# A change to a kernel

A Trainium2 kernel in raw Bass. Each change is traced through the code before it is run; then its result is given, and at the end why.

## The inputs

From the reference program:

~~~python
D_MODEL = 1024
BATCH = 1
SEQ = 512
DEPTH = 1
SSD_EXPAND = 2
D_INNER = SSD_EXPAND * D_MODEL
SSD_HEAD_DIM = 64
SSD_HEADS = D_INNER // SSD_HEAD_DIM
SSD_GROUPS = 8
SSD_STATE = 128
SSD_CONV = 5
SSD_CHUNK = 128
CONV_DIM = D_INNER + 2 * SSD_GROUPS * SSD_STATE
ATTN_HEAD_DIM = 64
ATTN_Q_HEADS = D_MODEL // ATTN_HEAD_DIM
ATTN_KV_HEADS = 4
ATTN_WIDTH = ATTN_Q_HEADS * ATTN_HEAD_DIM
KV_WIDTH = ATTN_KV_HEADS * ATTN_HEAD_DIM
WINDOW = 128
BLOCK = 128
N_BUCKETS = 32
MAX_DISTANCE = 128
D_FF = 4 * D_MODEL
EPS = 1e-6
IN_SPLITS = (D_INNER, CONV_DIM, 2 * SSD_HEADS, ATTN_WIDTH, KV_WIDTH, KV_WIDTH, 2 * D_MODEL)
N_IN = sum(IN_SPLITS)
N_MEM = 256
MIX_WIDTH = D_MODEL
M_HEADS = 4
M_WIDTH = MIX_WIDTH // 2
M_DV = M_WIDTH // M_HEADS
M_DK = M_DV // 2
CONV_K = 4
CHUNK = 64
F_BIAS_LO = 3.0
F_BIAS_HI = 6.0
A_HEADS = 4
A_DV = 128
A_WIDTH = A_HEADS * A_DV
Q_LORA = 256
KV_LORA = 128
NOPE_DIM = 128
ROPE_DIM = 64
A_QK = NOPE_DIM + ROPE_DIM
ROPE_THETA = 10000.0
X_HEADS = 4
def setup_inputs(seed=0):
    out = dict(first_inputs(seed))
    for name, value in second_inputs(seed + 1).items():
        if name != "x":
            out[name + "_2"] = value
    return out
def setup_inputs(seed=0):
    import zlib
    import numpy as np
    out = dict(_drawn_inputs(seed))
    spreads = {}
    factors = {'d_skip': 2.787,
     'attn_sink': 8.0,
     'norm_mix_g_2': 4.614,
     'conv_b_2': 7.895,
     'b_igate_2': 64.0,
     'm_out_g_2': 8.0,
     'cq_norm_g_2': 8.0,
     'ckv_norm_g_2': 6.325,
     'qk_norm_q_2': 8.0,
     'qk_norm_k_2': 8.0,
     'a_out_g_2': 7.409,
     'norm_x_g_2': 8.0,
     'norm_mem_g_2': 8.0,
     'xq_norm_g_2': 8.0,
     'xk_norm_g_2': 8.0,
     'norm_ffn_g_2': 4.51}
    for name, (base, spread) in spreads.items():
        noise = np.random.default_rng([zlib.crc32(name.encode()), seed]).standard_normal(out[name].shape)
        drawn = base * np.exp(spread * noise) if base else spread * noise
        out[name] = __import__('jax').numpy.asarray(drawn.astype(out[name].dtype))
    for name, factor in factors.items():
        out[name] = (out[name] * factor).astype(out[name].dtype)
    return out
~~~

## The kernel

This version passes the check below. Parts that the changes do not touch are left out, as marked.

~~~python
from contextlib import ExitStack
import numpy as np
import concourse.bass as bass
from concourse import mybir
F32 = mybir.dt.float32
F32R = mybir.dt.float32r
I32 = mybir.dt.int32
ALU = mybir.AluOpType
ACT = mybir.ActivationFunctionType
AX = mybir.AxisListType
P = 128
S = 512
T = S // P
D = 1024
DB = D // P
EPS = 1e-6
NEG = -1e30
D_INNER, GROUPS, STATE, HEADS, HD = 2048, 8, 128, 32, 64
R = HEADS // GROUPS
# ... lines 20 to 36 left out
ARENA = 10240
PIECES = 4
def build_program(nc, io, out):
    ctx = ExitStack()
    with ctx:
        def sb(name, shape, dt=F32):
            return ctx.enter_context(nc.sbuf_tensor(name, shape, dt))
        semaphores = {}
        def sem(name):
            if name not in semaphores:
                semaphores[name] = ctx.enter_context(nc.semaphore(name))
            return semaphores[name]
        table = sb("rel_table", [P, 16])
        warm = sb("warm", [P, 1])
        one = sb("one", [P, 1])
        lstat = sb("latent_stats", [P, 64])
        ident = sb("ident", [P, P])
# ... lines 54 to 59 stand in the diff
        h_hi = sb("h_hi", [P, DB, S], F32R)
        h_lo = sb("h_lo", [P, DB, S], F32R)
        with nc.sbuf_tensor("a_free_hi", [P, 16, S], F32) as a_free_hi, nc.sbuf_tensor("a_free_lo", [P, 16, S], F32) as a_free_lo:
            pass
# ... lines 64 to 75 stand in the diff
        mem_dram = nc.dram_tensor("mem_features_saved", [P, DB * N_MEM], F32)
        def A(off, n):
            return arena[:, off:off + n]
# ... lines 79 to 169 left out
        class Linear:
            made = []
# ... lines 172 to 184 left out
        def column_panels(w, c0, n, width=256):
# ... lines 186 to 198 left out
        L_ssd = []
# ... lines 200 to 280 left out
        def dve_link(ins):
            steps["dve"] += 1
            ins.then_inc(dve_steps, 1)
            nc.vector.wait_ge(dve_steps, steps["dve"])
        def counted(semaphore, before):
            return lambda k: (semaphore, before + k + 1)
        def pe_panel(pe, L, i, j0, X, koff=0, ntok=S, only=None, ready=None, ks=None):
# ... lines 288 to 293 left out
            for j, off in enumerate(L.offs):
# ... lines 295 to 297 left out
                bank = banks[(L.b0 + j0 * L.nb + j) % 4]
# ... lines 299 to 310 left out
        def pe_panel_rows(pe, L, i, X, ready, koff=0):
# ... lines 312 to 326 left out
        def pe_panel_with_root(pe, L, i):
            pe_panel(pe, L, i, i, h_x, only=0)
            root_sum_pe(pe)
# ... lines 330 to 336 stand in the diff
            pe.wait_ge(split_ready, L.p0 + i + 1)
            for j in range(T // 2):
                if only is not None and j != only:
                    continue
# ... lines 341 to 346 stand in the diff
                        for n, (a, b) in enumerate(((xh, wh), (xl, wh), (xh, wl))):
                            mm = pe.matmul(banks[blk % 4][:, t * width:(t + 1) * width], a[:, k, tok], b,
                                           start=(k == 0 and n == 0), stop=(k == L.kb - 1 and n == 2))
                mm.then_inc(acc_ready, 1)
        def pe_linear(pe, L, X, koff=0, ntok=S, ready=None):
# ... lines 352 to 360 left out
        def acc(L, b, p0=0, p1=P, n=S):
# ... lines 362 to 364 left out
        def preload(act, func):
# ... lines 366 to 368 left out
            act.activation(warm[:], one[:], func).then_inc(warmed, 1)
        h_x = (h_hi, h_lo)
# ... lines 371 to 374 left out
        def pe_to_features(pe, src, tiles, nb, ring=banks[4:8], ready=None, first=0):
# ... lines 376 to 385 left out
        def act_to_features(act, dst, d0, nb, gain, tiles, ring=banks[4:8], first=0):
# ... lines 387 to 393 left out
        def dve_to_features(dve, dst, d0, nb, gain, tiles, ring=banks[4:8], first=0):
# ... lines 395 to 420 left out
        def dve_row_stats(dve, n, width, per=1):
# ... lines 422 to 428 left out
            dve.tensor_scalar(var[:, 0:n], src, 1.0 / width, EPS, ALU.mult, ALU.add).then_inc(rs_var, 1)
# ... lines 430 to 500 left out
        def unscaled_act(act, gain, ready, dst=h_x, slow=False):
            for b in range(DB):
                act.wait_ge(*ready(b))
                act.activation(dst[0][:, b, :], xT[:, b, :], ACT.Copy, scale=colv(gain, b)).then_inc(nx_hi, 1)
# ... lines 505 to 513 left out
        def unscaled_dve(dve, gain, b, dst=h_x):
            dve.wait_ge(nx_hi, nx_n["hd"] + 1)
            nx_n["hd"] += 1
            dve.scalar_tensor_tensor(dst[1][:, b, :], xT[:, b, :], colv(gain, b), dst[0][:, b, :].bitcast(F32), ALU.mult, ALU.subtract).then_inc(nx_lo, 1)
# ... lines 518 to 521 left out
        def residual_dve(dve, L, dst, gain, beside=None):
# ... lines 523 to 559 left out
        def start_pe(pe):
            pe.wait_ge(x_scaled, T)
            for b in range(DB + 1):
                if b < DB:
                    pe_to_features(pe, XIN, T, b + 1, first=b)
                if b:
                    pe_panel(pe, L_dt, 0, 0, h_x, ready=counted(tp_free, 0), ks=range(b - 1, b))
        def start_act(act):
            preload(act, ACT.Sqrt)
            act_row_stats(act, [(XIN[:, t, :], XSQUARE[:, t, :]) for t in range(T)], T, x_landed)
        def start_scale_act(act):
# ... lines 571 to 576 stand in the diff
            for t in range(2):
                dve.tensor_scalar(XIN[:, t, :], XIN[:, t, :], rstd[:, t:t + 1], None, ALU.mult).then_inc(x_scaled, 1)
            dve.wait_ge(cols_ready, 1)
            dve_to_features(dve, h_x, 0, DB, gain_of("pre_mix"), T)
# ... lines 581 to 600 left out
        def act_evac(act, L, dst):
            for b in range(L.n * L.nb):
                act.wait_ge(acc_ready, L.b0 + b + 1)
                act.activation(dst(b), acc(L, b), ACT.Copy).then_inc(acc_free, 1)
        o = 0
        DTA = A(o, 256); o += 256
        ADT = A(o, 256); o += 256
        OUTD = A(o, 256); o += 256
# ... lines 609 to 615 stand in the diff
        d_c_h = "p (d c h) -> p d c h"
        def dt_stage_pe(pe):
            ssd_block_pe(pe, 0, 0)
# ... lines 619 to 621 left out
            mm.then_inc(dt_pe, 1)
            pe.wait_ge(cols_ready, 2)
            ssd_block_pe(pe, 0, 1)
            ssd_block_pe(pe, 0, 2)
            pe.wait_ge(dt_dve, 3)
            adt = ADT.rearrange(c_h, c=T)
            for n, m in enumerate((m_le[:], m_ge[:], m_gt[:].bitcast(F32), m_lt[:].bitcast(F32))):
# ... lines 629 to 634 stand in the diff
            act.activation(tmps[7][:, 0:64], colv("a_log", 0, 64), ACT.Exp).then_inc(dt_act, 1)
            act.wait_ge(dt_dve, 1)
            act.activation(tmps[2], tmps[1], ACT.Exp).then_inc(dt_act, 1)
            act.wait_ge(dt_dve, 2)
            act.activation(tmps[4], tmps[3], ACT.Ln).then_inc(dt_act, 1)
            act.wait_ge(dt_pe, 2)
            act.activation(OUTD, banks[5][:, 0:256], ACT.Exp).then_inc(dt_act, 1)
            act.activation(STW, banks[5][:, 256:512], ACT.Exp).then_inc(dt_act, 1)
# ... lines 643 to 646 left out
            act.drain().then_inc(dt_act, 1)
# ... lines 648 to 655 left out
        def dt_stage_dve(dve):
            v, nab, e, u, lnu, d1, m, ea = tmps
            dve.wait_ge(cols_ready, 2)
            dve.wait_ge(dt_pe, 1)
            bias = colv("dt_bias", 0, 64).unsqueeze(1).broadcast_to([P, T, 64])
            dve_link(dve.tensor_tensor(v.rearrange(c_h, c=T), banks[4][:, 0:256].rearrange(c_h, c=T), bias, ALU.add))
            dve.scalar_tensor_tensor(nab, v, -1.0, v, ALU.mult, ALU.min).then_inc(dt_dve, 1)
            dve.wait_ge(dt_act, 2)
            dve.tensor_scalar(u, e, 1.0, None, ALU.add).then_inc(dt_dve, 1)
            dve.wait_ge(dt_act, 3)
            dve.wait_ge(dt_dve, 2)
            softplus_tail(dve, e, u, lnu, d1, m, nab)
            dve_link(dve.scalar_tensor_tensor(DTA, v, 0.0, nab, ALU.max, ALU.add))
# ... lines 669 to 678 stand in the diff
            for d in range(2):
                dve.tensor_tensor(stw[:, d], stw[:, d], dtv[:, :, d, :], ALU.mult)
        PB = [A(SSD_O, 3072).rearrange("p (b s) -> p b s", b=6), A(SSD_O + 3072, 3072).rearrange("p (b s) -> p b s", b=6)]
# ... lines 682 to 692 stand in the diff
        XTOK = [last2[0].rearrange(t_f, t=T), xa[:, 0:1024].rearrange(t_f, t=T)]
        ZTOK = [last2[1].rearrange(t_f, t=T), xa[:, 1024:2048].rearrange(t_f, t=T)]
# ... lines 695 to 698 left out
        def both_states(n):
            return HS[:, n:6 - n:5 - 2 * n, :]
# ... lines 701 to 707 stand in the diff
        hp = "p (h f) -> p h f"
        def head(ap, d, c, g):
            return ap.rearrange(d_c_h, d=2, c=T)[:, d, c, g * R:(g + 1) * R]
        def head_c(ap, d, c, g):
            return ap.rearrange(c_h, c=T)[:, c, d * 32 + g * R:d * 32 + (g + 1) * R]
        def over(ap, n):
            return ap.unsqueeze(2).broadcast_to([P, R, n])
        def masked(m):
            return m[:].unsqueeze(1).broadcast_to([P, R, P])
        def ssd_block(L3, b):
            return L3[b // 2], b % 2
        def conv_center_act(act, g, b):
            L, j = ssd_block(L_ssd[g], b)
            cb = conv_column(g, b)
            act.wait_ge(acc_ready, L.b0 + j + 1)
            act.activation(PB[g % 2][:, b, :], acc(L, j), ACT.Identity, scale=colv(f"conv_w{CONV // 2}", cb),
                           bias=colv("conv_b", cb)).then_inc(conv_raw, 1)
        def conv_column(g, b):
            return (16 + g, 24 + g, 2 * g, 2 * g + 1)[b]
        def conv_dve(dve, g, b):
            L, j = ssd_block(L_ssd[g], b)
            src, dst = acc(L, j), PB[g % 2][:, b, :]
            dve.wait_ge(conv_raw, 4 * g + b + 1)
            mid = CONV // 2
            others = [k for k in range(CONV) if k != mid]
            for k in others:
                s = k - mid
                lo, hi = max(0, -s), S - max(0, s)
                ins = dve.scalar_tensor_tensor(dst[:, lo:hi], src[:, lo + s:hi + s], colv(f"conv_w{k}", conv_column(g, b)), dst[:, lo:hi],
                                               ALU.mult, ALU.add)
                if k != others[-1]:
                    dve_link(ins)
            ins.then_inc(acc_free, 1)
        def conv_act(act, g, b):
            L, j = ssd_block(L_ssd[g], b)
            dst = PB[g % 2][:, b, :]
            if b < 4:
                act.wait_ge(acc_free, L.b0 + j + 1)
                act.activation(dst, dst, ACT.Silu).then_inc(conv_done, 1)
# ... lines 747 to 749 left out
        TOK = ((0, 4), (2, 7), (3, 5))
        def tok_pe(pe, g, which):
            for n in which:
                b, bank = TOK[n]
                pe.wait_ge(conv_done, 4 * g + b + 1)
                if g and n < 2:
                    pe.wait_ge(w2_done, 4 * g)
# ... lines 757 to 761 left out
        def tok_act(act, g, which):
            x_ = XTOK[g % 2]
            dsts = (btok, x_[:, :, 0:128], x_[:, :, 128:256])
            for n in which:
                b, bank = TOK[n]
                act.wait_ge(gt_ready, 3 * g + n + 1)
                act.activation(dsts[n], banks[bank][:].rearrange(t_f, t=T), ACT.Copy).then_inc(gt_done, 1)
# ... lines 769 to 783 left out
        def states_pe(pe, g):
            pe.wait_ge(gt_done, 3 * g + 3)
            pe.wait_ge(xw_done, g + 1)
            for n in range(3):
                for d in range(2):
                    mm = pe.matmul(STATE_BANK[n][:, d * 256:(d + 1) * 256], btok[:, chunk_of(d, n), :], state(d, n), start=True, stop=True)
# ... lines 790 to 795 stand in the diff
                    dve.tensor_copy(both_states(0), src).then_inc(st_done, 1)
                    continue
                dve.wait_ge(st_done, 3 * g + n)
                kept = CHD[:, n, :, g * R:(g + 1) * R].unsqueeze(3).broadcast_to([P, 2, R, HD])
# ... lines 800 to 822 stand in the diff
            u = 4 * g + c
            pe.wait_ge(st_done, 3 * g + 3)
# ... lines 825 to 833 left out
            pe.wait_ge(w2_done, u + 1)
            for h in range(R):
# ... lines 836 to 844 stand in the diff
        def chunk_steps_pool(pool, g, c):
# ... lines 846 to 875 stand in the diff
            dve.wait_ge(df_exp, u + 1)
            dve.wait_ge(df_ready, 2 * u + 2)
            cb = banks[7][:, 0:128].unsqueeze(1).broadcast_to([P, R, P])
            dve_link(dve.tensor_tensor(banks[4][:].rearrange(hl, h=R), ex, cb, ALU.mult))
            dve.wait_ge(dm_done, u + 1)
            dve.tensor_tensor(EX, banks[4][:], DM, ALU.mult).then_inc(w2_done, 1)
        def chunk_out_dve(dve, g, c):
# ... lines 883 to 886 left out
            decay = OUTD.rearrange(d_c_h, d=2, c=T)[:, d0:d1, c, g * R:(g + 1) * R].unsqueeze(3).broadcast_to([P, d1 - d0, R, HD])
            dve.wait_ge(y_ready, u + 1)
            dve.wait_ge(acc_free, L_ssd[g][2].b0 + 2)
# ... lines 890 to 926 left out
        def gate_act(act, L, b, dst, c0):
            act.wait_ge(acc_ready, L.b0 + b + 1)
            act.activation(dst, acc(L, b), ACT.Sigmoid, bias=colv("b_gate", c0 + b)).then_inc(acc_free, 1)
        def attn_gate_act(act, b):
# ... lines 931 to 937 stand in the diff
                pe_panel(pe, L_gate_ssd, b // 2, b // 2, h_x, only=b % 2, ks=ks)
                return
            L, j = ssd_block(L_ssd[g], b)
            if b < 4:
                pe_panel(pe, L, 0, 0, h_x, only=j, ks=ks)
            else:
                pe_panel_tokens(pe, L, 0, 0, h_x, only=j)
# ... lines 945 to 966 stand in the diff
            pe.wait_ge(y_done, 4 * GROUPS)
            gnorm_pe(pe, GROUPS - 1)
            pe_panel(pe, L_ssd_out, 0, 0, a_x, ks=range(0, 2 * GROUPS - 2))
        HIGH_BY_ACT = list(range(L_ssd[1][1].p0, L_gate_ssd.p0)) + [L_attn[1][0].p0, L_attn[1][1].p0] + [L_mlp[0][0][0].p0 + 1, L_u.p0 + 1] + [L.p0 for L in (L_va, L_low, L_vb, *L_gate_m)] + [L_out2.p0 + 2, L_out2.p0 + 3] + list(range(L_kx.p0, L_vx.p0 + 2))
        high_by_act, low_by_dve = sem("high_by_act"), sem("low_by_dve")
        LOW_SHARED = [L_attn[1][0].p0, L_out2.p0 + 2]
        def split_low_dve(dve, panel):
            slot, half = panel % 2, slice(DB * P, DB * 2 * P)
            dve.wait_ge(high_by_act, HIGH_BY_ACT.index(panel) + 1)
            dve.tensor_tensor(w_lo[:, slot, half], raw[:, slot, half], w_hi[:, slot, half].bitcast(F32), ALU.subtract).then_inc(low_by_dve, 1)
        def split_high_act(act, L, i=0):
# ... lines 978 to 980 left out
            act.activation(w_hi[:, slot, 0:size], raw[:, slot, 0:size], ACT.Copy).then_inc(high_by_act, 1)
# ... lines 982 to 987 stand in the diff
            conv_act(act, 0, 4)
            for g in range(GROUPS):
                conv_act(act, g, 5)
                tok_act(act, g, (0, 1))
# ... lines 992 to 1000 stand in the diff
                        split_high_act(act, L_ssd[g + 1][2])
                    if g + 2 < GROUPS and c == 2:
                        split_high_act(act, L_ssd[g + 2][0])
                    if g and c == 0:
                        act_to_features(act, a_x, 2 * g - 2, 2, gnorm_gain(g - 1), T, GN_RING)
# ... lines 1006 to 1014 stand in the diff
                        preload(act, ACT.Exp)
            gate_act(act, L_gate_ssd, 5, SSD_GATE[5], 0)
            preload(act, ACT.Sqrt)
            gnorm_act(act, GROUPS - 1)
            for b in range(6, DB):
                gate_act(act, L_gate_ssd, b, SSD_GATE[b], 0)
            act_to_features(act, a_x, 2 * GROUPS - 2, 2, gnorm_gain(GROUPS - 1), T, GN_RING)
# ... lines 1022 to 1031 stand in the diff
                    if g and c == 0:
                        dve_to_features(dve, a_x, 2 * g - 2, 2, gnorm_gain(g - 1), T, GN_RING)
# ... lines 1034 to 1039 stand in the diff
        YS = A(0, 4096).rearrange("p (b s) -> p b s", b=8)
        mixed = sem("mixed")
# ... lines 1042 to 1091 left out
        def attn_pe(pe, units, mem, hooks=None):
            n0 = at_base["pe"]
            at_base["pe"] += len(units)
            def scores(u):
                n = n0 + u
                if n >= 2:
                    pe.wait_ge(at_m, n - 1)
                w = units[u]
                if "q_ready" in w:
                    pe.wait_ge(*w["q_ready"])
                for i, (qT, kT) in enumerate(w["q"]):
                    mm = pe.matmul(score_bank[n % 2][:, 0:w["n"]], qT, kT, start=(i == 0), stop=(i == len(w["q"]) - 1))
                mm.then_inc(at_s, 1)
# ... lines 1105 to 1195 left out
        br_ready, br_done = sem("br_ready"), sem("br_done")
# ... lines 1197 to 1200 left out
        def bias_act(act):
            act.wait_ge(br_ready, 1)
            act.activation(bias_row[0:16, :], banks[7][0:16, :], ACT.Copy, scale=8.0).then_inc(br_done, 1)
            act.wait_ge(br_done, 1)
# ... lines 1205 to 1221 left out
        def window_units():
            units = []
            for g in range(KV_HEADS):
                for r in range(REP):
                    h = g * REP + r
                    for n in range(T):
                        k0, k1 = max(0, n - 1) * P, min(T, n + 2) * P
                        j0 = k0 - (n - 1) * P
# ... lines 1230 to 1267 left out
        def window_q_act(act, g, b):
            L = L_attn[g][0]
            act.wait_ge(acc_ready, L.b0 + b + 1)
            for i, rows in enumerate(HALVES):
                act.activation(QS[g % 2][rows, 2 * b + i, :], acc(L, b)[rows], ACT.Copy).then_inc(wq_hi, 1)
# ... lines 1273 to 1374 left out
        def mix_act(act):
            for b in range(DB):
                act.wait_ge(mixed, b + 1)
                act.activation(a_hi[:, 8 + b, :], YS[:, b, :], ACT.Copy).then_inc(mix_hi, 1)
            act.wait_ge(mix_lo, DB)
            act.dma_start(XAGAIN, x_in).then_inc(x_loaded, 16)
            for i, gains in enumerate((io["qk_norm_q_2"], io["qk_norm_k_2"])):
                act.dma_start(m_ge[:, i * ROPE:(i + 1) * ROPE], gains[0, NOPE:A_QK].partition_broadcast(P)).then_inc(gains_loaded, 16)
# ... lines 1383 to 1391 left out
        def mix_dve(dve):
            def low(b):
                dve.wait_ge(mix_hi, b + 1)
                dve.tensor_tensor(a_lo[:, 8 + b, :], YS[:, b, :], a_hi[:, 8 + b, :].bitcast(F32), ALU.subtract).then_inc(mix_lo, 1)
# ... lines 1396 to 1428 left out
        def mlp_act(act, k):
            for half in range(2):
                L1, L2 = L_mlp[k][half]
                def high(b):
                    act.wait_ge(acc_free, L1.b0 + b + 1)
                    act.activation(a_hi[:, b, :], SQR[b % 2], ACT.Copy).then_inc(ml_hi, 1)
# ... lines 1435 to 1453 left out
        def mlp_dve(dve, k):
            for half in range(2):
                L1, L2 = L_mlp[k][half]
                n0 = 32 * k + 16 * half
                def low(b):
                    dve.wait_ge(ml_hi, n0 + b + 1)
                    dve.tensor_tensor(a_lo[:, b, :], SQR[b % 2], a_hi[:, b, :].bitcast(F32), ALU.subtract).then_inc(ml_lo, 1)
# ... lines 1461 to 1483 left out
        def split_act(act, src, d, n=S):
            sp_n["act"] += 1
            act.activation(a_hi[:, d, 0:n], src, ACT.Copy).then_inc(sp_hi, 1)
        def split_dve(dve, src, d, n=S):
            sp_n["dve"] += 1
            dve.wait_ge(sp_hi, sp_n["dve"])
            dve.tensor_tensor(a_lo[:, d, 0:n], src, a_hi[:, d, 0:n].bitcast(F32), ALU.subtract).then_inc(sp_lo, 1)
# ... lines 1491 to 1494 left out
        RING = [A(2048, 512), A(2560, 512)]
# ... lines 1496 to 1503 left out
        CONV_IN = [a_free_hi[:, b, :] for b in (13, 14, 5, 6)]
# ... lines 1505 to 1530 left out
        QN, KN = a_free_hi[:, 4:8, :], a_free_lo[:, 4:8, :]
# ... lines 1532 to 1536 left out
        ml = {k: sem("ms_" + k) for k in ("gates", "rows", "rows_in", "conv", "uc", "qk", "act", "dve", "pe", "arg", "exp", "w", "num", "out", "sq", "inverse", "padded", "bc", "head", "ss", "root")}
# ... lines 1538 to 1561 left out
        def rope_tables_act(act):
            act.wait_ge(lt["ang"], 1)
            k, c = A(2176, 128), A(2304, 128)
            for dst, src, sign in ((SINM, k, -1.0), (SINP, k, 1.0), (COS, c, 1.0)):
                act.activation(dst.rearrange("p t f -> p (t f)"), src, ACT.Sin, scale=sign).then_inc(lt["sin"], 1)
# ... lines 1567 to 1584 left out
        def conv_dve2(dve):
# ... lines 1586 to 1588 left out
            for b in range(5):
                if b < 4:
                    dst, src = RING[b % 2], CONV_IN[b]
# ... lines 1592 to 1629 left out
        def gate_rows_dve(dve):
# ... lines 1631 to 1633 left out
            zero = cmask[0:4, 0:1].broadcast_to([4, S])
# ... lines 1635 to 1646 left out
        def tokens_act(act, L, i, dst, func=ACT.Copy, width=None, only=None):
            width = width or L.w
# ... lines 1649 to 1690 left out
        def q_block_act(act, i):
            t, j = i // 2, i % 2
            bank = acc(L_uq, i, 0, P, 384)
# ... lines 1694 to 1744 left out
        def turn_pe(pe, f):
# ... lines 1746 to 1749 left out
            bank = turned_bank(f)
# ... lines 1751 to 1763 left out
        def turned_act(act, f):
            act.wait_ge(lt["turn"], f + 1)
            bank = turned_bank(f)
# ... lines 1767 to 1769 left out
            else:
                dst, gain, t = (QN, "qn", f) if f < 4 else (KN, "kn", f - 6)
# ... lines 1772 to 1784 left out
        def mlstm_pe(pe):
# ... lines 1786 to 1821 left out
            mm.then_inc(ml["rows"], 1)
# ... lines 1823 to 1857 left out
        def mlstm_num_pe(pe, h, part=range(T)):
# ... lines 1859 to 1869 left out
        def mlstm_bc_pe(pe, h):
# ... lines 1871 to 1874 left out
            pe.matmul(BC[h % 2][:], ident[:, h:h + 1].broadcast_to([P, P]), DECAY_ROWS, start=True, stop=True).then_inc(ml["bc"], 1)
        def mlstm_arg_dve(dve, h):
            dve.wait_ge(ml["bc"], h + 1)
            blocks = "p (t f) -> p t f"
            dve.tensor_tensor(MDIAG[h % 2].rearrange(blocks, t=T), BC[h % 2][:].rearrange(blocks, t=T),
                              MMASK.unsqueeze(1).broadcast_to([P, T, P]), ALU.add).then_inc(ml["arg"], 1)
# ... lines 1881 to 1890 left out
        def mlstm_act(act):
# ... lines 1892 to 1930 left out
            act.wait_ge(ml["rows"], 1)
# ... lines 1932 to 2022 left out
        def latent_units():
            units = []
            for h in range(A_HEADS):
                rows = slice(64 * (h % 2), 64 * (h % 2) + 64)
# ... lines 2027 to 2087 left out
        def heads_query_pool(pool):
# ... lines 2089 to 2091 left out
            for h in range(M_HEADS):
                rows = (m_lt[:, 64:65], m_gt[:, 63:64])[h % 2].bitcast(F32)
                pool.tensor_tensor(Q_PADDED[:, h, :], QM[:, h // 2, :], rows.broadcast_to([P, S]), ALU.mult).then_inc(ml["padded"], 1)
        def memory_pool(pool):
# ... lines 2096 to 2099 left out
            for k in parts:
                pool.tensor_tensor(h_hi[:, k, 0:N_MEM], memory[:, k], one[:].unsqueeze(2).broadcast_to([P, 2, N_MEM]), ALU.mult).then_inc(mem_hi, 1)
# ... lines 2102 to 2175 left out
        def key_act(act, i):
            bank = acc(L_kx, i)
            act.wait_ge(acc_ready, L_kx.b0 + i + 1)
            act.activation(XKT[:, :, i * 256:(i + 1) * 256], bank.rearrange("p (t f) -> p t f", t=X_TILES), ACT.Copy)
            act.activation(K_SQ[i], bank, ACT.Square).then_inc(acc_free, 1)
# ... lines 2181 to 2235 left out
        def cross_dve(dve):
            residual_dve(dve, L_out2, a_upper_x, "norm_x", lambda d: split_low_dve(d, L_out2.p0 + 2))
            t_h_f = "p t (h f) -> p t h f"
            for i in range(2):
                dve.wait_ge(acc_free, L_kx.b0 + i + 1)
                dve.tensor_reduce(lstat[:, 4 * i:4 * i + 4], K_SQ[i].rearrange("p (n f) -> p n f", f=X_HD), AX.X, ALU.add).then_inc(xk_red, 1)
# ... lines 2242 to 2247 left out
            for i in range(2):
                for b in (2 * i, 2 * i + 1):
                    dve.wait_ge(acc_free, L_qx.b0 + b + 1)
                    dve.tensor_reduce(lstat[:, 8 + 4 * b:12 + 4 * b], Q_SQ[b].rearrange("p (n f) -> p n f", f=X_HD), AX.X, ALU.add).then_inc(xq_red, 1)
# ... lines 2252 to 2269 left out
        def _(sp):
            cols_sync(sp, first_cols, first_cols_loaded)
            for L in Linear.made:
# ... lines 2273 to 2275 left out
                def load(i, j0):
# ... lines 2277 to 2280 left out
                    dst = raw[:, slot, 0:L.kb * L.w].rearrange("p (k n) -> p k n", k=L.kb)
                    if L.pieces:
                        for at, k, width, c, n, src in L.pieces:
                            part = raw[:, slot, at:at + k * width].rearrange("p (k n) -> p k n", k=k)[:, :, c:c + n]
                            sp.dma_start(part, src).then_inc(raw_landed[slot], 16)
                    elif L.parts == 1:
                        sp.dma_start(dst, L.src(i)).then_inc(raw_landed[slot], 16)
                    else:
                        for half, src in enumerate(L.src(i)):
                            n = L.w // 2
                            sp.dma_start(dst[:, :, half * n:(half + 1) * n], src).then_inc(raw_landed[slot], 16)
# ... lines 2292 to 2299 left out
        def _(pool):
# ... lines 2301 to 2309 left out
            pool.affine_select(out=cmask[:, 384:512], in_=cmask[:, 384:512], compare_op=ALU.is_ge, fill=NEG, base=0,
                               pattern=[[-1, P]], channel_multiplier=1).then_inc(const_made, 1)
            pool.wait_ge(const_made, N_CONST - 2)
            for m, src in ((m_gt, GT), (m_lt, LT)):
# ... lines 2314 to 2321 stand in the diff
                for n, first in enumerate((L_mlp[0][0][0], L_u)):
                    if panel == first.p0 + 2:
                        post_pool(pool, n)
                if panel == L_if.p0:
                    rope_gains_pool(pool)
            def split(idx, slot, size, landed, free):
# ... lines 2328 to 2337 left out
                for k in range(0 if by_act else PIECES):
                    part = slice(k * n, (k + 1) * n)
                    pool.tensor_tensor(w_hi[:, slot, part], raw[:, slot, part], one[:].broadcast_to([P, n]), ALU.mult).then_inc(split_hi, 1)
                shared = isinstance(idx, int) and idx in LOW_SHARED
                for k in range(PIECES // 2 if shared else PIECES):
                    part = slice(k * n, (k + 1) * n)
# ... lines 2344 to 2400 left out
            finish_act(act)
# ... lines 2402 to 2407 stand in the diff
            ssd_stage_dve(dve)
# ... lines 2409 to 2459 left out
    return {"onehot": onehot, "rope_inv": (np.float32(1.0) / np.float32(10000.0) ** step).astype(np.float32)}
# ... lines 2461 to 2467 stand in the diff
        arrays[f"in_{name}"] = a
        io[name] = nc.dram_tensor(f"in_{name}", a.shape, mybir.dt.from_np(a.dtype), kind="ExternalInput").ap()
    out = nc.dram_tensor("out_x", (1, S, D), F32, kind="ExternalOutput").ap()
# ... lines 2471 to 2473 left out
~~~

## The check

Each version is built for the chip and then run in the instruction-level simulator with its race detector on. The run must end, and the outputs must be finite and agree with the reference within bounds. A version can fail by a data race, a semaphore race, a deadlock, NaN or inf, wrong values, a read of memory that it has not written, or a refusal by the build. The simulator fills memory that was never written with NaN and refuses most reads of bytes that still belong to an earlier tile. The race detector takes semaphore waits and drains, with what follows from them, as order. Queue order serves between TensorE's matmuls and transposes, except in the row-tile case below; on another engine it does not order a compute instruction's write after an earlier compute instruction's read, whatever the distance. It also counts as data races, when nothing orders them, two engines on one PSUM bank and 32-partition quadrant, reads included; two matmuls from different row tiles of one tiling mode into one bank and quadrant; and two Pool instructions in which different Q7 cores both read or both write the same 16 partitions, the cores being counted from each operand's start partition. A wait on an engine's compute instruction covers its earlier compute instructions. Most reads of SBUF or PSUM bytes last written under another tensor's name are refused, padding included.

## Change 1, to the kernel above

~~~diff
--- before.py
+++ after.py
@@ -54,6 +54,7 @@
         m_le = sb("m_le", [P, P])
         m_ge = sb("m_ge", [P, P])
         cmask = sb("cmask", [P, S])
+        pick = sb("pick", [P, 44])
         raw = sb("w_raw", [P, 2, 2048])
         w_hi = sb("w_hi", [P, 2, 2048], F32R)
         w_lo = sb("w_lo", [P, 2, 2048], F32R)
@@ -64,12 +65,15 @@
         a_hi = sb("a_hi", [P, 16, S], F32R)
         a_lo = sb("a_lo", [P, 16, S], F32R)
         xT = sb("x_features", [P, DB, S])
+        with nc.sbuf_tensor("arena_rounded", [P, ARENA], F32R) as arena_rounded:
+            pass
         arena = sb("arena", [P, ARENA])
         banks = [ctx.enter_context(nc.psum_tensor(f"bank{i}", [P, 512], F32)) for i in range(8)]
         m_gt = sb("m_gt", [P, P], F32R)
         m_lt = sb("m_lt", [P, P], F32R)
         cols = sb("cols", [P, 624])
         small = sb("small", [P, 128])
+        moving = sb("decay_moving", [P, 2 * T - 1, S], F32R)
         ones = one[:].broadcast_to([P, P])
         bias_row_dram = nc.dram_tensor("bias_row", [16, 512], F32)
         bias_dram = nc.dram_tensor("bias_rows", [P + 1, 16, 512], F32)
@@ -330,7 +334,7 @@
             pe_panel(pe, L, i, i, h_x, only=1, ks=range(0, 4))
             root_row_pe(pe)
             pe_panel(pe, L, i, i, h_x, only=1, ks=range(4, DB))
-        def pe_panel_tokens(pe, L, i, j0, X, only=None, width=None):
+        def pe_panel_tokens(pe, L, i, j0, X, only=None, width=None, between=None):
             xh, xl = X
             slot = (L.p0 + j0) % 2
             width = width or L.w
@@ -341,6 +345,8 @@
                 blk = L.b0 + i * L.nb + j
                 pe.wait_ge(acc_free, blk - 3)
                 for t in range(2):
+                    if t and between:
+                        between()
                     tok = slice((2 * j + t) * P, (2 * j + t + 1) * P)
                     for k in range(L.kb):
                         wh, wl = (w[:, slot, k * width:(k + 1) * width] for w in (w_hi, w_lo))
@@ -571,6 +577,12 @@
             act.wait_ge(x_rstd, 1)
             for t in range(2, T):
                 act.activation(XIN[:, t, :], XIN[:, t, :], ACT.Copy, scale=rstd[:, t:t + 1]).then_inc(x_scaled, 1)
+        PICK_J, PICK_G, PICK_RG = pick[:, 0:R], pick[:, R:R + GROUPS], pick[:, 12:44]
+        pick_made = sem("pick_made")
+        def picks_dve(dve):
+            dve.tensor_reduce(PICK_J, ident[:].rearrange("p (m j) -> p j m", j=R), AX.X, ALU.add)
+            dve_link(dve.tensor_reduce(PICK_RG, ident[:].rearrange("p (m j) -> p m j", j=R), AX.X, ALU.add))
+            dve.tensor_reduce(PICK_G, PICK_RG.rearrange("p (r g) -> p g r", g=GROUPS), AX.X, ALU.add).then_inc(pick_made, 1)
         def start_dve(dve):
             dve_row_stats(dve, T, D)
             dve.drain().then_inc(x_rstd, 1)
@@ -609,7 +621,8 @@
         STW = A(o, 256); o += 256
         CHD = A(o, 256).rearrange("p (n d h) -> p n d h", n=T, d=2); o += 256
         SSD_O = o
-        adt_split, dt_dve, dt_act, dt_pe = sem("adt_split"), sem("dt_dve"), sem("dt_act"), sem("dt_pe")
+        dt_dve, dt_act, dt_pe = sem("dt_dve"), sem("dt_act"), sem("dt_pe")
+        cs_ready, cs_hi, cs_lo = sem("cs_ready"), sem("cs_hi"), sem("cs_lo")
         dtT = A(SSD_O, 512)
         tmps = [A(SSD_O + 512 + 256 * i, 256) for i in range(8)]
         c_h = "p (c h) -> p c h"
@@ -629,6 +642,12 @@
                 d = n % 2
                 pe.matmul(banks[5][:, n * 128:(n + 1) * 128], m, adt[:, :, d * 32:d * 32 + 32], start=True, stop=True)
             pe.matmul(banks[6][:, 0:256], ones[:], ADT, start=True, stop=True).then_inc(dt_pe, 1)
+            pe.wait_ge(br_done, 1)
+            for d, m in enumerate((m_le, m_ge)):
+                pe.wait_ge(adt_rows, d + 1)
+                for c in range(T):
+                    mm = pe.matmul(CS_BANK[d][:, c * P:(c + 1) * P], ADT_ROWS[d][:, c * P:(c + 1) * P], m[:], start=True, stop=True)
+                mm.then_inc(cs_ready, 1)
         def dt_stage_act(act):
             act.wait_ge(acc_ready, L_dt.b0 + 1)
             act.activation(dtT[0:64, :], acc(L_dt, 0, 0, 64), ACT.Copy).then_inc(acc_free, 1)
@@ -669,10 +688,9 @@
             ab = ea[:, 0:64].unsqueeze(1).broadcast_to([P, T, 64])
             dve.scalar_tensor_tensor(ADT.rearrange(c_h, c=T), DTA.rearrange(c_h, c=T), -1.0, ab, ALU.mult, ALU.mult).then_inc(dt_dve, 1)
             dve.wait_ge(dt_dve, 3)
-            rounded = a_hi[:, 10, 0:256]
-            dve_link(dve.tensor_copy(rounded, ADT))
-            dve.tensor_copy(ADT_HI, rounded.bitcast(F32))
-            dve.tensor_tensor(ADT_LO, ADT, rounded.bitcast(F32), ALU.subtract).then_inc(adt_split, 2)
+            for d in range(2):
+                rows = ADT.rearrange(c_h, c=T)[:, :, d * 32:d * 32 + 32].unsqueeze(2).broadcast_to([P, T, 4, 32])
+                dve.tensor_copy(ADT_ROWS[d].rearrange("p (c r h) -> p c r h", c=T, r=4), rows).then_inc(adt_rows, 1)
             dve.wait_ge(dt_act, 5)
             dtv = DTA.rearrange("p (c d h) -> p c d h", c=T, d=2)
             stw = STW.rearrange(d_c_h, d=2, c=T)
@@ -682,11 +700,43 @@
         o = SSD_O + 6144
         RF, RB, EX, DM = (A(o + 512 * i, 512) for i in range(4))
         o += 2048
-        ADT_HI, ADT_LO, ADT_BOTH = A(o, 256), A(o + 256, 256), A(o, 512); o += 512
-        DECAYS = [[t[:, b + i, :] for t in (a_hi, a_lo) for b in (10, 12)] for i in range(2)]
-        FAST = GROUPS - 2
-        def masks_made(u):
-            return 4 * min(u + 1, FAST * T) + 2 * max(0, u + 1 - FAST * T)
+        RB_AT = o - 3 * 512
+        BACK = A(o, 512); o += 512
+        ADT_ROWS, adt_rows = [PB[1][:, d, :] for d in range(2)], sem("adt_rows")
+        CS_BANK = (banks[4], banks[7])
+        CS_T, CS_S = [a_lo[:, 12 + d, :] for d in range(2)], [a_hi[:, 12 + d, :] for d in range(2)]
+        STILL = [[arena_rounded[:, SSD_O + 3072 * i + (4 + d) * 512:SSD_O + 3072 * i + (5 + d) * 512] for d in range(2)] for i in range(2)]
+        mv_made, st_made, cs_set, dm_back, dm_min = sem("mv_made"), sem("st_made"), sem("cs_set"), sem("dm_back"), sem("dm_min")
+        def moving_of(c, d):
+            n = 2 * c + d
+            return moving[:, n, :] if n < 2 * T - 1 else arena_rounded[:, RB_AT:RB_AT + 512]
+        def sums_set_pool(pool):
+            pool.memset(a_free_lo[:, 12:14, :], -1.0).then_inc(cs_set, 1)
+            pool.memset(a_free_hi[:, 12:14, :], 1.0).then_inc(cs_set, 1)
+        def sums_high_act(act):
+            act.wait_ge(cs_set, 2)
+            for d in range(2):
+                act.wait_ge(cs_ready, d + 1)
+                act.activation(CS_T[d][0:64], CS_BANK[d][0:64], ACT.Copy)
+                act.activation(CS_S[d][64:128], CS_BANK[d][64:128], ACT.Copy).then_inc(cs_hi, 1)
+        def sums_low_dve(dve):
+            for d in range(2):
+                dve.wait_ge(cs_hi, d + 1)
+                for part, rows in ((CS_T[d], slice(32, 64)), (CS_S[d], slice(96, 128))):
+                    ins = dve.tensor_tensor(part[rows], CS_BANK[d][rows], part[rows].bitcast(F32), ALU.subtract)
+                ins.then_inc(cs_lo, 1)
+        def moving_pool(pool, g, c):
+            if c == 0:
+                pool.wait_ge(pick_made, 1)
+                pool.wait_ge(cs_lo, 2)
+            for d in range(2):
+                sums = CS_T[d].bitcast(F32)[:, c * P:(c + 1) * P].unsqueeze(1).broadcast_to([P, R, P])
+                pool.tensor_tensor(moving_of(c, d).rearrange("p (h l) -> p h l", h=R), sums, over(PICK_J, P), ALU.mult).then_inc(mv_made, 1)
+        def still_pool(pool, g, c):
+            if g >= 2:
+                pool.wait_ge(df_ready, 8 * (g - 2) + 7)
+            for d in range(2):
+                pool.tensor_tensor(STILL[g % 2][d], CS_S[d].bitcast(F32), PICK_G[:, g:g + 1].broadcast_to([P, S]), ALU.mult).then_inc(st_made, 1)
         assert o <= ARENA, o
         t_f = "p (t f) -> p t f"
         last2 = [t[:, 14:16, :].rearrange("p b s -> p (b s)") for t in (a_free_hi, a_free_lo)]
@@ -701,7 +751,7 @@
         conv_raw, conv_done = sem("conv_raw"), sem("conv_done")
         st_ready, st_done, xw_done = sem("st_ready"), sem("st_done"), sem("xw_done")
         gt_ready, gt_done = sem("gt_ready"), sem("gt_done")
-        df_ready, df_exp, w2_done, r_done = sem("df_ready"), sem("df_exp"), sem("w2_done"), sem("r_done")
+        df_ready, df_exp, w2_done = sem("df_ready"), sem("df_exp"), sem("w2_done")
         dm_part, dm_done = sem("dm_part"), sem("dm_done")
         y_ready, y_done = sem("y_ready"), sem("y_done")
         hl = "p (h l) -> p h l"
@@ -790,6 +840,8 @@
                 mm.then_inc(st_ready, 1)
         def states_dve(dve, g):
             for n in range(3):
+                if n == 2:
+                    chunk_least_dve(dve, g, 0)
                 dve.wait_ge(st_ready, 3 * g + n + 1)
                 src = STATE_BANK[n][:].rearrange("p (d f) -> p d f", d=2)
                 if n == 0:
@@ -800,23 +852,22 @@
                 d_h_f = "p d (h f) -> p d h f"
                 dve_link(dve.tensor_tensor(both_states(n).rearrange(d_h_f, h=R), both_states(n - 1).rearrange(d_h_f, h=R), kept, ALU.mult))
                 dve.tensor_tensor(both_states(n), both_states(n), src, ALU.add).then_inc(st_done, 1)
-        def chunk_scores_pe(pe, g, c):
+        def chunk_decay_pe(pe, g, c):
             u = 4 * g + c
-            pe.wait_ge(r_done, masks_made(u))
+            pe.wait_ge(st_made, 2 * g + 2)
+            if g == 0:
+                pe.wait_ge(mv_made, 2 * c + 2)
             if c == 0:
                 pe.wait_ge(gt_done, 3 * g + 3)
+                pe.wait_ge(st_done, 3 * g + 1)
             else:
                 pe.wait_ge(w2_done, u)
-            if g < FAST:
-                pairs = [(m[:], DECAYS[u % 2][2 * d + i]) for d, m in enumerate((m_gt, m_lt)) for i in range(2)]
-            else:
-                pairs = [(m_gt[:].bitcast(F32), RF), (m_lt[:].bitcast(F32), RB)]
-            for i, (m, decay) in enumerate(pairs):
-                mm = pe.matmul(banks[4][:], m, decay, start=(i == 0), stop=(i == len(pairs) - 1))
+            for d, bank in enumerate((banks[4], banks[7])):
+                mm = pe.matmul(bank[:], STILL[g % 2][d][:, c * P:(c + 1) * P], moving_of(c, d), start=True, stop=True)
             mm.then_inc(df_ready, 1)
-            if c == 0:
-                pe.wait_ge(st_done, 3 * g + 1)
+        def chunk_scores_pe(pe, g, c):
             sl = slice(c * P, (c + 1) * P)
+            pe.wait_ge(dm_back, 4 * g + c + 1)
             pe.wait_ge(conv_done, 4 * g + 2)
             pe.matmul(banks[7][:, 0:128], PB[g % 2][:, 0, sl], PB[g % 2][:, 1, sl], start=True, stop=True).then_inc(df_ready, 1)
         def chunk_out_pe(pe, g, c):
@@ -836,9 +887,13 @@
                 mm = pe.matmul(banks[5][:, h * HD:(h + 1) * HD], EX.rearrange(hl, h=R)[:, h, :], XTOK[g % 2][:, c, h * HD:(h + 1) * HD],
                                start=True, stop=True)
             mm.then_inc(y_ready, 1)
+        def chunk_back_act(act, g, c):
+            u = 4 * g + c
+            act.wait_ge(df_ready, 2 * u + 1)
+            act.activation(BACK, banks[7][:], ACT.Copy).then_inc(dm_back, 1)
         def chunk_act(act, g, c):
             u = 4 * g + c
-            act.wait_ge(df_ready, 2 * u + 1)
+            act.wait_ge(dm_min, u + 1)
             if u >= 1:
                 act.wait_ge(y_ready, u)
             act.activation(EX, banks[4][:], ACT.Exp).then_inc(df_exp, 1)
@@ -846,30 +901,23 @@
             u = 4 * g + c
             if u >= 1:
                 pool.wait_ge(w2_done, u)
-            forward, backward = DM, RF if g < FAST else ADT_BOTH
+            forward, backward = DM, RF
             for dst, m, d in ((forward, m_le, 0), (backward, m_ge, 1)):
                 pool.tensor_tensor(dst.rearrange(hl, h=R), masked(m), over(head_c(DTA, d, c, g), P), ALU.mult).then_inc(dm_part, 1)
             pool.wait_ge(dm_part, 2 * u + 2)
             pool.tensor_tensor(DM, forward, backward, ALU.add).then_inc(dm_done, 1)
-        def chunk_masks_pool(pool, g, c):
-            u = 4 * g + c
-            before = u - (2 if g < FAST else 1)
-            if before >= 0:
-                pool.wait_ge(df_ready, 2 * before + 1)
-            if u == 0:
-                pool.wait_ge(adt_split, 2)
-            if u == FAST * T:
-                pool.wait_ge(dm_done, u)
-            for d, m in enumerate((m_le, m_ge)):
-                made = ((DECAYS[u % 2][2 * d], ADT_HI), (DECAYS[u % 2][2 * d + 1], ADT_LO)) if g < FAST else (((RF, RB)[d], ADT),)
-                for dst, src in made:
-                    pool.tensor_tensor(dst.rearrange(hl, h=R), masked(m), over(head_c(src, d, c, g), P), ALU.mult).then_inc(r_done, 1)
-        masks_before = {}
+        sums_before = {L_ssd[0][2].p0: [(sums_set_pool,)]}
         for g in range(GROUPS):
             p = L_ssd[g][2].p0
-            for k, make, c in ((2, chunk_masks_pool, 0), (3, chunk_steps_pool, 0), (3, chunk_masks_pool, 1), (4, chunk_steps_pool, 1),
-                               (4, chunk_masks_pool, 2), (4, chunk_steps_pool, 2), (4, chunk_masks_pool, 3), (5, chunk_steps_pool, 3)):
-                masks_before.setdefault(p + k, []).append((make, g, c))
+            for k, make, c in ((2, still_pool, 0), (3, chunk_steps_pool, 0), (4, chunk_steps_pool, 1), (4, chunk_steps_pool, 2), (5, chunk_steps_pool, 3)):
+                sums_before.setdefault(p + k, []).append((make, g, c))
+            if g == 0:
+                for c, k in enumerate((2, 3, 4, 4)):
+                    sums_before[p + k].append((moving_pool, g, c))
+        def chunk_least_dve(dve, g, c):
+            u = 4 * g + c
+            dve.wait_ge(dm_back, u + 1)
+            dve.tensor_tensor(banks[4][:], banks[4][:], BACK, ALU.min).then_inc(dm_min, 1)
         def chunk_weights_dve(dve, g, c):
             u = 4 * g + c
             ex = EX.rearrange(hl, h=R)
@@ -931,7 +979,7 @@
             gate_act(act, L_gate_attn[b], 0, ATTN_GATE[b], DB + b)
         START_BLOCKS = (0, 1)
         PE_BLOCKS = ((2,), (3,), (4,), (5,))
-        CONV_BLOCKS = ((0,), (1,), (2,), (3,))
+        CONV_BLOCKS = ((), (1,), (2,), (3,))
         SILU_BLOCKS = ((0,), (1,), (2,), (3, 4))
         def ssd_block_pe(pe, g, b, ks=None):
             if g == GROUPS:
@@ -945,22 +993,29 @@
         def ssd_stage_pe(pe):
             for b in range(3, 6):
                 ssd_block_pe(pe, 0, b)
+            pe.wait_ge(cs_lo, 2)
             for g in range(GROUPS):
                 tok_pe(pe, g, (0, 1))
                 ssd_block_pe(pe, g + 1, START_BLOCKS[0])
                 tok_pe(pe, g, (2,))
                 ssd_block_pe(pe, g + 1, START_BLOCKS[1])
                 states_pe(pe, g)
+                chunk_decay_pe(pe, g, 0)
                 for c in range(T):
-                    chunk_scores_pe(pe, g, c)
                     for b in PE_BLOCKS[c]:
+                        scores = lambda g=g, c=c: chunk_scores_pe(pe, g, c)
+                        if b >= 4 and g + 1 < GROUPS:
+                            L, j = ssd_block(L_ssd[g + 1], b)
+                            pe_panel_tokens(pe, L, 0, 0, h_x, only=j, between=scores)
+                            continue
+                        ssd_block_pe(pe, g + 1, b, range(0, 4))
+                        scores()
                         if g and c == 0:
-                            ssd_block_pe(pe, g + 1, b, range(0, 3))
                             pe.wait_ge(st_done, 3 * g + 3)
                             gnorm_pe(pe, g - 1)
-                            ssd_block_pe(pe, g + 1, b, range(3, DB))
-                        else:
-                            ssd_block_pe(pe, g + 1, b)
+                        ssd_block_pe(pe, g + 1, b, range(4, DB))
+                    if c + 1 < T:
+                        chunk_decay_pe(pe, g, c + 1)
                     chunk_out_pe(pe, g, c)
             for b in range(6, DB):
                 ssd_block_pe(pe, GROUPS, b)
@@ -982,6 +1037,8 @@
         def ssd_stage_act(act):
             for b in range(4):
                 conv_center_act(act, 0, b)
+                if b == 1:
+                    sums_high_act(act)
                 if b:
                     conv_act(act, 0, b - 1)
             conv_act(act, 0, 3)
@@ -992,9 +1049,12 @@
                 if g + 1 < GROUPS:
                     split_high_act(act, L_ssd[g + 1][1])
                 tok_act(act, g, (2,))
+                if g + 1 < GROUPS:
+                    conv_center_act(act, g + 1, 0)
                 preload(act, ACT.Sqrt if g else ACT.Exp)
                 if g:
                     gnorm_act(act, g - 1)
+                chunk_back_act(act, g, 0)
                 for c in range(T):
                     chunk_act(act, g, c)
                     if g + 1 < GROUPS and c == 0:
@@ -1006,9 +1066,13 @@
                     if g + 1 < GROUPS:
                         for b in CONV_BLOCKS[c]:
                             conv_center_act(act, g + 1, b)
+                        if c + 1 < T:
+                            chunk_back_act(act, g, c + 1)
                         for b in SILU_BLOCKS[c]:
                             conv_act(act, g + 1, b)
                     else:
+                        if c + 1 < T:
+                            chunk_back_act(act, g, c + 1)
                         for b in SILU_BLOCKS[c]:
                             gate_act(act, L_gate_ssd, b, SSD_GATE[b], 0)
                     if c + 1 < T:
@@ -1022,10 +1086,14 @@
         def ssd_stage_dve(dve):
             for b in range(4):
                 conv_dve(dve, 0, b)
+                if b == 1:
+                    sums_low_dve(dve)
             for g in range(GROUPS):
                 state_inputs_dve(dve, g)
                 if g:
                     gnorm_dve(dve, g - 1)
+                if g + 1 < GROUPS:
+                    conv_dve(dve, g + 1, 0)
                 states_dve(dve, g)
                 for c in range(T):
                     chunk_weights_dve(dve, g, c)
@@ -1034,6 +1102,8 @@
                     if g + 1 < GROUPS:
                         for b in CONV_BLOCKS[c]:
                             conv_dve(dve, g + 1, b)
+                    if c + 1 < T:
+                        chunk_least_dve(dve, g, c + 1)
                     chunk_out_dve(dve, g, c)
             gnorm_dve(dve, GROUPS - 1)
             dve_to_features(dve, a_x, 2 * GROUPS - 2, 2, gnorm_gain(GROUPS - 1), T, GN_RING)
@@ -2314,8 +2384,8 @@
                 pool.tensor_tensor(m[:], src, one[:].broadcast_to([P, P]), ALU.mult).then_inc(const_made, 1)
             pool.wait_ge(const_made, N_CONST)
             def beside(panel):
-                for make, g, c in masks_before.get(panel, ()):
-                    make(pool, g, c)
+                for make, *at in sums_before.get(panel, ()):
+                    make(pool, *at)
                 if panel == L_out2.p0:
                     heads_query_pool(pool)
                     memory_pool(pool)
@@ -2402,6 +2472,7 @@
         @block.vector
         def _(dve):
             dve.wait_ge(const_made, N_CONST)
+            picks_dve(dve)
             start_dve(dve)
             dt_stage_dve(dve)
             stage_end(dve, "dve")
@@ -2461,7 +2532,7 @@
 def kernel(**inputs):
     import concourse.bacc as bacc
     from concourse.bass_utils import run_bass_kernel_spmd
-    nc = bacc.Bacc("TRN2", target_bir_lowering=False, num_devices=1)
+    nc = bacc.Bacc("TRN2", target_bir_lowering=False, num_devices=1, dynamic_dma_scratch_size=1024)
     arrays, io = {}, {}
     for name, a in {**inputs, **constants()}.items():
         a = np.ascontiguousarray(a)
~~~

### Trace

1. Hunks in order:
 - New tensor `pick` [P,44] is added.
 - `arena_rounded` (F32R) is opened and closed, then `arena` takes the same place.
 - `moving` [P,7,512] F32R is added.
 - `pe_panel_tokens` gains a `between` hook.
 - `picks_dve` and `pick_made` are added.
 - `adt_split` goes. `cs_ready`, `cs_hi` and `cs_lo` come.
 - The PE forms cumulative sums into banks 4 and 7.
 - DVE copies ADT into `ADT_ROWS` (PB[1] blocks 0 and 1).
 - `CS_T`/`CS_S` (a_lo/a_hi blocks 12, 13), `STILL`, `BACK`, `sums_set_pool`, `sums_high_act`, `sums_low_dve`, `moving_pool` and `still_pool` are added.
 - `r_done` goes, with `chunk_masks_pool`.
 - `chunk_decay_pe`, `chunk_back_act` and `chunk_least_dve` are added.
 - Conv block 0 moves earlier on ACT and DVE.
 - The Pool schedule becomes `sums_before`.
 - The DMA scratch becomes 1024.

2. Space. `moving` takes 7*512*4 = 14336 bytes and `pick` 176 bytes per partition. The scratch argument drops to 1024, against the usual 16 KiB reserve the Trainium skill gives for SBUF. That releases about 15360 bytes, so growth is covered. Arena offset `o`: `ADT_HI/LO/BOTH` took 512, and `BACK` takes 512 in their place. The assertion on `o` is unchanged.

3. Do the picks select rightly? `PICK_J` sums ident over m, so it holds 1 where p%4 == j. `PICK_RG` is 1 at m = p//4, and `PICK_G` folds m = 8r+g over r. A head is 4g+j, and rows are 32r+h, so the product picks head 4g+j in each of four row groups. `dve_link` stands between `PICK_RG` and its reader. Since `PICK_J` is issued earlier on DVE, a wait on `pick_made` covers it too.

4. Are the sums right? lhsT is ADT_ROWS chunk c, 128 columns = 4 copies of 32 heads; rhs is m. The bank gets partition 32r+h, column l. In `CS_T`, rows 0..31 are high and 32..63 low. In `CS_S`, rows 64..95 are high and 96..127 low. The other halves are meant to be -1 in `CS_T` and 1 in `CS_S`. The product over K gives cs[l]-cs[s] for the chosen head. The wrong-direction sum is nonnegative, so `ALU.min` keeps the decay of the right direction; the diagonal gives about 0. The algebra holds.

5. Banks 4 and 7 in the decay loop. For c=0, PE writes both banks and raises `df_ready` to 2u+1. ACT copies bank 7 to `BACK`, raising `dm_back` to u+1. DVE waits for that and takes the minimum in bank 4, then `dm_min` lets ACT exponentiate. PE writes scores in bank 7 only after `dm_back` u+1, and `df_ready` reaches 2u+2. `chunk_weights_dve` reads both and raises `w2_done` to u+1. For c+1, PE waits `w2_done` u+1 through `u = 4g+c+1`. The last chunk, u=31, closes likewise. `BACK` is rewritten after `df_ready`, which follows `w2_done`, which follows the DVE read. The minimum has one PSUM input and one SBUF input, which the Trainium skill's PSUM page permits.

6. Does moving conv block 0 cause a cycle? PE issues block 0 of g+1 before `tok_pe(...,(2,))`. ACT takes the center after `tok_act(2,)`, and DVE convolves before `states_dve`. PE needs `gt_done`, already raised by then. No cycle appears here. `ADT_ROWS` is overwritten by conv of g=1 only after PE passed the sum matmuls and later raised `acc_ready`.

7. `STILL` and the eighth `moving` slot. Both are written under `arena_rounded` and read by PE under `arena_rounded`. `STILL[0]` occupies SSD_O+2048..3072, which is PB[0] blocks 4 and 5; conv writes only blocks 0..3. The last `moving` slot is the old `RB`, and backward steps now use `RF`. The names agree on these accesses.

8. Who writes all 128 partitions of `CS_T[d]`? ACT: `act.activation(CS_T[d][0:64], ...)`. DVE rewrites rows 32..63. Rows 64..127 receive only `pool.memset(a_free_lo[:, 12:14, :], -1.0)`. The tensor `a_free_lo` is a different one: it was opened and closed just before `a_hi` and `a_lo` took those bytes. `CS_T` is `a_lo[:, 12 + d, :]`. `moving_pool` reads `CS_T[d].bitcast(F32)[:, c * P:(c + 1) * P]`, all 128 partitions, through the `a_lo` name. Bytes last written under `a_free_lo` are thus read as `a_lo`.

9. Same for `CS_S`: ACT writes rows 64..127, while rows 0..63 come only from `pool.memset(a_free_hi[:, 12:14, :], 1.0)`. `still_pool` reads `CS_S[d].bitcast(F32)` in full, a view of `a_hi`. Could a bitcast excuse it? A bitcast keeps the tensor, `a_hi`; it does not turn it into `a_free_hi`. Could a later write under `a_hi` cover the rows? None printed does. The check refuses most reads of bytes last written under another tensor's name, these Pool reads among them, and this happens on the first call, g=0, on every schedule.

10. Order of that first call. At panel p+2 the list holds `still_pool(0,0)` first, then `moving_pool(0,0)`, and only the latter waits `pick_made` and `cs_lo`. For g<2 `still_pool` has no wait of its own. If `beside` runs after the split of p+2, `high_by_act` carries order from the PE's `cs_lo` wait through `gt_ready`; if before, the read of `CS_S` races DVE's low part. The lines placing the `beside` call are left out, so this race stays possible only.

11. Weighing: the wrong-name read in steps 8 and 9 is certain whatever the schedule; the race in step 10 rests on unseen lines. The arithmetic, bank handoffs and space hold. The forecast is that the run will be refused when Pool first reads the memset halves of `CS_S` or `CS_T` under the `a_hi`/`a_lo` names.

Verdict before the run: it reads memory that it has not written, or goes out of bounds (chance of passing: 14 in 100).

### Result

The version failed with a data race.

~~~text
RaceCondition: Single-core race (core 0)
READ(a_hi) without proper synchronization with prior op WRITE(a_hi) which is Activation instruction #41, but this READ is only synchronized with Activation instructions through #37.
Prior Instruction I-2644 : ACT Activation out=[dt.float32r@a_hi_set+530432:[[8192, 64], [1, 512]]] in=[dt.float32@bank4_set+32768:[[512, 64], [1, 512]], 0, 1, 0] func=ActivationFunctionType.Copy  update:S[cs_hi]++1
Current Instruction I-688 :  PL TensorTensor out=[dt.float32r@arena_rounded_set+3328:[[10240, 128], [1, 512]]] in=[dt.float32@a_hi_set+6144:[[8192, 128], [1, 512]], dt.float32@pick_set+4:[[44, 128], [0, 512]]] op=AluOpType.mult  update:S[st_made]++1
~~~

## Trying a fix

Step 10 found it: I-688 is `still_pool(0, 0)` reading `CS_S[0]`; I-2644, Activation #41, writes its rows 64 to 127, and Pool is ordered only through #37. `still_pool` must wait for `pick_made` and `cs_lo`. The memsets of steps 8 and 9 need `a_hi`/`a_lo` names.

~~~diff
--- before.py
+++ after.py
@@ -712,6 +712,8 @@
             return moving[:, n, :] if n < 2 * T - 1 else arena_rounded[:, RB_AT:RB_AT + 512]
         def sums_set_pool(pool):
-            pool.memset(a_free_lo[:, 12:14, :], -1.0).then_inc(cs_set, 1)
-            pool.memset(a_free_hi[:, 12:14, :], 1.0).then_inc(cs_set, 1)
+            unit = one[:].unsqueeze(2).broadcast_to([P, 2, S])
+            zero = m_gt[:, P - 1:P].bitcast(F32).unsqueeze(2).broadcast_to([P, 2, S])
+            pool.tensor_tensor(a_lo[:, 12:14, :], zero, unit, ALU.subtract).then_inc(cs_set, 1)
+            pool.tensor_tensor(a_hi[:, 12:14, :], unit, unit, ALU.mult).then_inc(cs_set, 1)
         def sums_high_act(act):
             act.wait_ge(cs_set, 2)
@@ -734,4 +736,7 @@
                 pool.tensor_tensor(moving_of(c, d).rearrange("p (h l) -> p h l", h=R), sums, over(PICK_J, P), ALU.mult).then_inc(mv_made, 1)
         def still_pool(pool, g, c):
+            if g == 0:
+                pool.wait_ge(pick_made, 1)
+                pool.wait_ge(cs_lo, 2)
             if g >= 2:
                 pool.wait_ge(df_ready, 8 * (g - 2) + 7)
~~~

`cs_lo` at 2 follows both `cs_hi` increments and `cs_set`, so every writer of `CS_S` precedes the read. `moving_pool(0, 0)` already waits there next in Pool's queue, so no new cycle arises. The fills now write exact -1 and 1 as `a_lo` and `a_hi`; -1 rests on the last column of `m_gt` being zero, which its use as a row mask supports. A fault in left-out lines may still show later. Chance of passing: 77 in 100.

The patched version passed the check.

The run confirms the two waits together with the new fills; neither hunk ran alone, and the patched version was not run on a chip. The waits cure the race. The same waits left in `moving_pool` are now redundant. That the last column of `m_gt` is zero rested on left-out lines; the values that passed bear it out.

## Why change 1 failed

The deciding rule is the check's: only waits and drains, with what follows from them, order different engines. The Trainium skill's overview page likewise says engines run in parallel and meet only through semaphores. Before the change, `chunk_masks_pool` held `if u == 0: pool.wait_ge(adt_split, 2)` ahead of its first read; `still_pool` got no such wait. A chip is exposed too: Pool may multiply old bytes and give wrong decays (not run).

The trace in hindsight. Step 10 reached the place but left it "possible only" and named only DVE's low part; the message names ACT's copy. Its condition on the unseen `beside` call was sound: the message shows Pool ordered only through Activation #37, so the order that `high_by_act` could have carried was not in place at that read. Step 11 then ranked the race below the name fault, so its forecast named the wrong failure.

Steps 8 and 9 are right that the memset rows went in under `a_free_lo` and `a_free_hi`. The run stopped on the race at the very read that step 9 blames, so whether that refusal would follow is likely but not run. The patched version lacks this fault: it writes the constants under `a_lo` and `a_hi`, a matter for the checker, since the closed tensors held the same bytes.

Step 7 missed that `STILL[0][0]`, SSD_O+2048 to SSD_O+2560, also covers `tmps[6]` and `tmps[7]`, which DVE's dt stage uses. With no `cs_lo` wait ahead of it, no printed line ordered that overwrite; left-out lines may have, and the message does not report it. The wait in `still_pool` orders it in any case.

To carry over. When a change adds several consumers of one new buffer on a queue, find the one issued first in the schedule list and check that the producer waits, or other waits from which the same order follows, stand at or before it, not only in a later sibling. Check its destination's old users against the same wait.
